# A change to a kernel

A Trainium2 kernel in raw Bass. Each change is traced through the code before it is run; then its result is given, and at the end why.

## The inputs

From the reference program:

~~~python
D_MODEL = 1024
BATCH = 1
SEQ = 256
DEPTH = 1
DEC_BATCH = 8
DEC_SEQ = 1
PAST_LEN = 2048
PAGE_SIZE = 128
POOL_WIDTH = 1024
POOL_WINDOWS = (2, 4, 8, 16)
POOL_GROUPS = len(POOL_WINDOWS)
POOL_GROUP_WIDTH = POOL_WIDTH // POOL_GROUPS
POOL_BUF = max(POOL_WINDOWS) - 1
RET_HEADS = 4
RET_QK_DIM = D_MODEL // RET_HEADS
RET_V_DIM = 2 * D_MODEL // RET_HEADS
RET_QK_WIDTH = RET_HEADS * RET_QK_DIM
RET_V_WIDTH = RET_HEADS * RET_V_DIM
RET_CHUNK = 128
ROPE_BASE = 10000.0
IN_SIZES = (POOL_WIDTH, RET_QK_WIDTH, RET_QK_WIDTH, RET_V_WIDTH, RET_V_WIDTH, D_MODEL, D_MODEL)
IN_WIDTH = sum(IN_SIZES)
IN_SPLITS = tuple(int(s) for s in np.cumsum(IN_SIZES)[:-1])
N_EXPERTS = 32
TOP_K = 4
D_EXPERT = D_MODEL
SWIGLU_LIMIT = 7.0
SWIGLU_ALPHA = 1.702
N_MOD = 6
EPS = 1e-6
kernel_name = "pool_retention_moe_adaln_decode_step"
_drawn_inputs = setup_inputs
def setup_inputs(seed: int = 0) -> dict:
    key = jax.random.key(seed)
    ks = jax.random.split(key, 24)
    f32 = jnp.float32
    D, E, F = D_MODEL, N_EXPERTS, D_EXPERT
    def nrm(k, shape, scale):
        return jax.random.normal(k, shape, f32) * scale
    return {
        "x_prompt": nrm(ks[0], (BATCH, SEQ, D), 1.0),
        "x_sample": nrm(ks[1], (DEC_BATCH, DEC_SEQ, D), 1.0),
        "c_prompt": nrm(ks[2], (BATCH, D), 1.0),
        "c_sample": nrm(ks[3], (DEC_BATCH, D), 1.0),
        "state_pool": nrm(ks[4], (DEPTH, DEC_BATCH, POOL_BUF, POOL_WIDTH), 1.0),
        "state_ret": nrm(ks[5], (DEPTH, DEC_BATCH, RET_HEADS, RET_QK_DIM, RET_V_DIM), 1.0),
        "w_ada": nrm(ks[6], (DEPTH, D, N_MOD * D), 0.5 * D ** -0.5),
        "b_ada": nrm(ks[7], (DEPTH, N_MOD * D), 0.02),
        "norm1_g": 1.0 + nrm(ks[8], (DEPTH, D), 0.1),
        "w_in": nrm(ks[9], (DEPTH, D, IN_WIDTH), D ** -0.5),
        "w_pool": nrm(ks[10], (DEPTH, POOL_GROUPS, POOL_GROUP_WIDTH, POOL_GROUP_WIDTH), POOL_GROUP_WIDTH ** -0.5),
        "pool_scale": 1.0 + nrm(ks[11], (DEPTH, POOL_WIDTH), 0.1),
        "w_up_pool": nrm(ks[12], (DEPTH, POOL_WIDTH, D), POOL_WIDTH ** -0.5),
        "w_up_ret": nrm(ks[13], (DEPTH, RET_V_WIDTH, D), RET_V_WIDTH ** -0.5),
        "w_out": nrm(ks[14], (DEPTH, D, D), D ** -0.5),
        "norm2_g": 1.0 + nrm(ks[15], (DEPTH, D), 0.1),
        "w_router": nrm(ks[16], (DEPTH, D, E), D ** -0.5),
        "b_router": nrm(ks[17], (DEPTH, E), 0.01),
        "w_expert_in": nrm(ks[18], (DEPTH, E, D, 2 * F), D ** -0.5),
        "b_expert_in": nrm(ks[19], (DEPTH, E, 2 * F), 0.01),
        "w_expert_out": nrm(ks[20], (DEPTH, E, F, D), F ** -0.5),
        "b_expert_out": nrm(ks[21], (DEPTH, E, D), 0.01),
        "final_norm_g": 1.0 + nrm(ks[22], (D,), 0.1),
    }
def setup_inputs(seed=0):
    import zlib
    import numpy as np
    out = dict(_drawn_inputs(seed))
    spreads = {}
    factors = {'pool_scale': 2.763, 'b_router': 7.716, 'b_expert_in': 29.991, 'b_expert_out': 36.611}
    for name, (base, spread) in spreads.items():
        noise = np.random.default_rng([zlib.crc32(name.encode()), seed]).standard_normal(out[name].shape)
        drawn = base * np.exp(spread * noise) if base else spread * noise
        out[name] = __import__('jax').numpy.asarray(drawn.astype(out[name].dtype))
    for name, factor in factors.items():
        out[name] = (out[name] * factor).astype(out[name].dtype)
    return out
~~~

## The kernel

This version passes the check below. Parts that the changes do not touch are left out, as marked.

~~~python
from contextlib import ExitStack
import numpy as np
import concourse.bass as bass
from concourse import mybir
F32 = mybir.dt.float32
F32R = mybir.dt.float32r
BF16 = mybir.dt.bfloat16
U32 = mybir.dt.uint32
I32 = mybir.dt.int32
ALU = mybir.AluOpType
ACT = mybir.ActivationFunctionType
AX = mybir.AxisListType.X
P = 128
D = 1024
KC = D // P
TP, TS = 256, 8
T = TP + TS
NB = 1 + TS
COL = 512
HEADS, QK, VD = 4, 256, 512
# ... lines 21 to 29 left out
GROUP = 32
ADA_CHUNKS = 12
ADA_FIRST = 4
ADA_TURNED = (7, 4, 7)
IN_BLOCKS = IN_W // COL
IN_ORDER = (0, 1, 4, 5, 2, 3, 6, 7, 8, 9, 10, 11, 12, 13, 14, 15, 16, 17)
PLAIN = 10
STATE_AT = [(11, 2), (11, 3)] + [(p, j) for p in range(12, 16) for j in range(3)] + [(16, 0), (16, 1)]
# ... lines 38 to 43 stand in the diff
EXT = PAD + TP
POOL_GW = D // len(WINDOWS)
SKIP = 4096.0
SLOTS = 32
SIDES = P // SLOTS
QUARTER = D // SIDES
OVERS = 8
ITEMS = E + T * TOPK // SLOTS
SLOT_STEPS = 2
DUES, BASES = 264, 384
ACC = 4
FED_OUT, FED_SAMPLES, FED_ROWS, FED_ALL = (2, 7, 10), (3, 8), 6, 11
BEGIN_AT = 24
SUM_ROWS, SUM_SAMPLES, SUM_ALL = 5, (2, 4, 6), 7
CHUNKS = 6
GAMMA = [float(np.exp(np.log(np.float32(1) - np.float32(2) ** np.float32(-5 - h)))) for h in range(HEADS)]
TILES = [(0, P), (P, P), (TP, TS)]
# ... lines 61 to 67 stand in the diff
    _at += _w
CONST_W = _at
EARLY_W = CONST["ones"][0] + P
def constant_table():
    t = np.zeros((P, CONST_W), np.float32)
    def put(name, a):
        a = np.asarray(a, np.float32).reshape(a.shape[0], -1)
        t[:a.shape[0], CONST[name][0]:CONST[name][0] + a.shape[1]] = a
# ... lines 76 to 78 left out
    put("cos", np.cos(ang))
    put("sin", np.sin(ang))
    lg = np.log(1.0 - 2.0 ** (-5.0 - np.arange(HEADS)))
    j, i = np.arange(P)[:, None], np.arange(TP)[None, :]
    put("decay", np.stack([np.where(i >= j, np.exp(g * np.maximum(i - j, 0)), 0.0) for g in lg], 1))
    put("kdecay", np.stack([np.exp(g * (TP - 1 - (np.arange(P) + P * a))) for a in range(2) for g in lg], 1))
    put("ident", np.eye(P))
    put("upper", np.triu(np.ones((P, P)), 1))
    put("ones", np.ones((P, P)))
# ... lines 88 to 90 left out
    put("cntinv", np.tile(np.stack([1.0 / np.minimum(w, np.arange(TP) + 1) for w in WINDOWS]).reshape(1, -1), (P, 1)))
# ... lines 92 to 100 left out
def trunk_kernel(nc, x_prompt, x_sample, c_prompt, c_sample, state_pool, state_ret, w_ada, b_ada, norm1_g, w_in,
                 w_pool, pool_scale, w_up_pool, w_up_ret, w_out, norm2_g, w_router, b_router, w_expert_in,
                 b_expert_in, w_expert_out, b_expert_out, final_norm_g, consts,
                 y_prompt, y_sample, new_pool_prompt, new_ret_prompt, new_pool_sample, new_ret_sample):
# ... lines 105 to 107 left out
    with ctx:
        top = [(nc.sbuf_base + 63) // 64 * 64]
        def at(name, shape, offset, dt=F32):
            return nc.alloc_sbuf_tensor_at(name, shape, dt, offset=offset)
        def size(shape, dt=F32):
            return (int(np.prod(shape[1:])) * (2 if dt == BF16 else 4) + 31) // 32 * 32
        def new(name, shape, dt=F32):
            t = at(name, shape, top[0], dt)
            top[0] += size(shape, dt)
            return t
        dead_at = top[0] + 4 * CONST["ones"][0]
# ... lines 119 to 125 left out
        sq_at = top[0]
# ... lines 127 to 129 left out
        dead_end = top[0]
        ring_at = top[0]
        ring = [new(f"ring{s}", [P, KC, COL]) for s in range(RING)]
        work = top[0]
        projT = new("projT", [P, NCH, T])
        h_at = top[0]
        hT = new("hT", [P, KC, T])
        v_at = top[0]
        vtok = new("vtok", [P, 3, HEADS * VD])
        misc = top[0]
        top[0] += 2 * 4096
        c_at = top[0]
        scoresT = new("scoresT", [P, 2, TP + P])
        s_stage_at = top[0]
        s_stage = new("s_stage", [P, 2, VD])
        q_mask = new("q_mask", [P, 2 * HEADS, TS, TS])
        assert top[0] <= nc.sbuf_usable_end, (top[0], nc.sbuf_usable_end)
        xtok = at("xtok", [P, 3, D], v_at)
        rows72 = at("rows72", [72, P], v_at + 12288)
        crow = at("crow", [NB, D], v_at + 12800)
        csil = at("csil", [NB, D], v_at + 16896)
        cT = at("cT", [P, KC, GROUP], c_at)
        gate_at = work + G0 * T * 4
        ext = at("ext", [P, KC, EXT], gate_at)
        sum2 = at("sum2", [P, KC, EXT], gate_at + size([P, KC, EXT]))
        sum4 = at("sum4", [P, 6, EXT], gate_at + 2 * size([P, KC, EXT]))
        spool = at("spool", [TS * BUF, D], gate_at + size([P, KC, EXT]))
        rot_a = at("rot_a", [P, HEADS, T], gate_at)
        rot_b = at("rot_b", [P, HEADS, T], gate_at + size([P, HEADS, T]))
        w_mix = at("w_mix", [P, KC, POOL_GW], gate_at + 16 * T * 4)
        extS = at("extS", [P, KC, TS, 16], gate_at + 23936)
        u_rows = at("u_rows", [BUF + TS, D], gate_at + 28032)
        v_split = at("v_split", [96, HEADS * VD], gate_at + 28 * T * 4, BF16)
        sel_split = at("sel_split", [96, TS * P], sq_at, BF16)
        v_half = at("v_half", [TS, D], gate_at + 25344, BF16)
        vslot = at("vslot", [P, KC, COL], v_at)
        o_rows = at("o_rows", [TS, HEADS * VD], v_at + 16384)
        o_rs = at("o_rs", [P, HEADS, T], v_at + 16384)
        mod_stage = [at("mod_stage0", [P, COL], work)] + [at(f"mod_stage{b}", [P, COL], s_stage_at + 2048 * (b - 1)) for b in (1, 2)]
        b_rows = [at(f"b_rows{b}", [P, COL], misc + 2048 * b) for b in range(2)]
        kdec = at("kdec", [P, 2, D], misc)
        o_sq = [at(f"o_sq{b}", [P, 4, T], misc + b * size([P, 4, T])) for b in range(2)]
        outer = at("outer", [P, 2, 2, VD], misc)
        mergedT = projT[:, K0:K0 + KC, :]
        top[0] = work
        moe_ring = list(ring) + [new(f"moe_ring{s}", [P, KC, COL]) for s in range(RING, CHUNKS)]
# ... lines 176 to 179 left out
        assert top[0] <= work + (G0 + 16) * T * 4
        top[0] = work + (G0 + 16) * T * 4
        xs = at("xs", [P, KC, T], top[0])
# ... lines 183 to 185 left out
        onehot = at("onehot", [P, 3, TOPK, E], top[0])
        act = new("act", [2 * SLOTS, COL])
        product = at("product", [P, 3, TOPK, E], top[0])
        glu_g = new("glu_g", [2 * SLOTS, COL])
        glu_l = new("glu_l", [2 * SLOTS, COL])
        glu_s = new("glu_s", [2 * SLOTS, COL])
        ostage = new("ostage", [SLOTS, D])
        assert top[0] <= h_at
        top[0] = h_at
        sh_first = new("sh_first", [TS, D])
        sh_sample = new("sh_sample", [TS, D])
        lin = at("lin", [2 * SLOTS, COL], h_at)
        assert top[0] <= v_at
        rows_at = top[0] = v_at
        rows = new("rows", [P, 3, D])
        assert top[0] <= v_at + 12544
        top[0] = v_at + 12544
# ... lines 203 to 211 left out
        assert top[0] <= v_at + 14848
        top[0] = v_at + 14848
# ... lines 214 to 218 left out
        slot_rows = new("slot_rows", [P, TP])
        slot_samples = new("slot_samples", [P, SIDES * TS])
        sample_sum = new("sample_sum", [SIDES * TS, QUARTER])
        slot_f = new("slot_f", [P, 1])
        zero_h = new("zero_h", [P, COL], BF16)
        gate_all = new("gate_all", [P, D])
        assert top[0] <= v_at + 27136
# ... lines 226 to 231 stand in the diff
        sw = new("sw", [NB, E])
        up_a = at("up_a", [P, T], top[0])
        up_b = at("up_b", [P, T], top[0] + size([P, T]))
        picked = new("picked", [P, 3, P])
        bias_sel = new("bias_sel", [96, SLOTS], BF16)
        slot_v = new("slot_v", [P, 3, E, 2])
        rankm = new("rankm", [P, 3, E])
# ... lines 239 to 246 left out
        wsum = new("wsum", [P, 3])
        rstd3 = new("rstd3", [P, 3])
        small = new("small", [P, 16])
        maskt = new("maskt", [P, 3, E])
        bias_out = new("bias_out", [96, SLOTS], BF16)
        upper_h = new("upper_h", [P, P], BF16)
        ones_h = new("ones_h", [P, P], BF16)
# ... lines 254 to 259 stand in the diff
        b_half = at("b_half", [96, D], work + G0 * T * 4 + size([96, D]), BF16)
        y_out = [at(f"y_out{t}", [P, D], ring_at + 4096 * t) for t in range(3)]
        y_in = [at(f"y_in{t}", [P, D], rows_at + 4096 * t) for t in range(2)]
        y_sq = [at(f"y_sq{t}", [P, D], ring_at + 12288 + 4096 * t) for t in range(3)]
        ps = ctx.enter_context(nc.psum_tensor("ps", [P, 8, 512], F32))
        def const(name, rows=P):
            a, w = CONST[name]
            return ct[0:rows, a:a + w]
        ident = const("ident")
        ones = const("ones")
# ... lines 270 to 277 left out
        def sem(name):
            return ctx.enter_context(nc.semaphore(name))
# ... lines 280 to 291 left out
        var_ready, std_ready = sem("var_ready"), sem("std_ready")
        ada_ready, ada_staged, ada_turned, mod_ready = sem("ada_ready"), sem("ada_staged"), sem("ada_turned"), sem("mod_ready")
        normed, h_ready = sem("normed"), sem("h_ready")
        in_ready = sem("in_ready")
        even_taken, odd_taken = sem("even_taken"), sem("odd_taken")
        pool_step, pool_done = sem("pool_step"), sem("pool_done")
        tail_turned, tail_copied, tail_stored = sem("tail_turned"), sem("tail_copied"), sem("tail_stored")
        v_turned, v_copied = sem("v_turned"), sem("v_copied")
        rotated, mask_ready = sem("rotated"), sem("mask_ready")
        k_turned, k_copied = sem("k_turned"), sem("k_copied")
        scored, score_taken = sem("scored"), sem("score_taken")
        o_ready, o_taken = sem("o_ready"), sem("o_taken")
        state_ready, state_taken, state_stored = sem("state_ready"), sem("state_taken"), [sem("state_stored0"), sem("state_stored1")]
        v_spread, outer_ready, s_updated = sem("v_spread"), sem("outer_ready"), sem("s_updated")
        so_done = sem("so_done")
        so_rows, so_turned, so_copied = sem("so_rows"), sem("so_turned"), sem("so_copied")
        o_squared, o_added, o_summed = sem("o_squared"), sem("o_added"), sem("o_summed")
        o_normed = sem("o_normed")
        pooled_s = sem("pooled_s")
        mix_ready, mix_taken = sem("mix_ready"), sem("mix_taken")
        up_ready, up_taken = sem("up_ready"), sem("up_taken")
        out_ready, x1_ready = sem("out_ready"), sem("x1_ready")
        dve_step = sem("dve_step")
        route_in, bias_in, mask_sum = sem("route_in"), sem("bias_in"), sem("mask_sum")
# ... lines 316 to 320 left out
        lt_ready, lt_turned, rstd3_ready = sem("lt_ready"), sem("lt_turned"), sem("rstd3_ready")
        rows_ready = sem("rows_ready")
# ... lines 323 to 347 left out
        def spot(i):
            half = slice(4 * (i % 2), 4 * (i % 2) + 4)
# ... lines 350 to 360 left out
        def _(sp):
            def columns(w, c):
                return w.rearrange("(k p) n -> p k n", p=P)[:, :, c * COL:(c + 1) * COL]
# ... lines 364 to 389 left out
            for i in range(shared + 2):
                fetch(i)
            sp.wait_ge(pool_done, 1)
            sp.wait_ge(pooled_s, 1)
            sp.dma_start(w_mix[:], w_pool[0].rearrange("g (c p) n -> p (g c) n", p=P)).then_inc(mix_in, 16)
            sp.wait_ge(in_ready, 4 * (ADA_CHUNKS - ADA_FIRST))
            for i in range(2):
# ... lines 397 to 403 stand in the diff
                fetch(shared - (ADA_CHUNKS - ADA_FIRST) + p)
            ret = [w_up_ret[0, r * D:(r + 1) * D] for r in range(2)]
            for i in range(2):
                sp.wait_ge(st_stored[i], 16 * 2 * TS // SPOTS)
            sp.wait_ge(so_done, TS - 1)
            up(ring[0][:], loaded[0], ret[0], 0)
            sp.wait_ge(in_ready, 4 * (IN_BLOCKS - 1))
# ... lines 411 to 425 left out
            def expert(e, j):
                if j < 4:
                    src = w_expert_in[0, e, 2 * P * j:2 * P * (j + 1)].rearrange("(p a) n -> p (a n)", a=2)
                else:
                    src = w_expert_out[0, e, COL * (j - 4):COL * (j - 3)].rearrange("(p a) n -> p (a n)", a=4)
                sp.dma_start(moe_ring[j][:].rearrange("p k n -> p (k n)"), src).then_inc(moe_loaded[j], 16)
            sp.wait_ge(up_ready, 3 * KC)
            sp.wait_ge(bias_split, 1)
            for j in (1, 2):
                expert(0, j)
            sp.wait_ge(up_taken, 2 * KC)
            for j in (3, 5):
                expert(0, j)
            sp.wait_ge(out_ready, 4)
# ... lines 440 to 445 stand in the diff
                for j in range(CHUNKS):
                    sp.wait_ge(chunk_used[j], due)
                    expert(e, j)
            for t, (t0, n) in enumerate(TILES):
                sp.wait_ge(y_ready, t + 1)
                dst = y_prompt[0, t0:t0 + n] if t < 2 else y_sample[:, 0]
                sp.dma_start(dst, y_out[t][0:n]).then_inc(y_stored, 16)
            sp.wait_ge(y_stored, 48)
            sp.wait_ge(tail_stored, 48)
            for par in range(2):
                sp.wait_ge(state_stored[par], 16 * HEADS)
            for i in range(SPOTS):
                sp.wait_ge(st_stored[i], 16 * 2 * TS // SPOTS)
        @block.tensor
        def _(pe):
            def turn(out, in_):
                return nc.tensor.transpose(out, in_, ident[0:in_.shape[0], 0:in_.shape[0]])
            pe.wait_ge(const_in, 16)
            pe.wait_ge(c_silu, 1)
            for k in range(KC):
                mm = turn(ps[:, 7, k * NB:(k + 1) * NB], csil[:, k * P:(k + 1) * P])
            mm.then_inc(c_turned, 1)
# ... lines 468 to 476 left out
            def sum_squares(base):
                for k in range(KC):
                    pe.wait_ge(sq_ready, base + k + 1)
                    nc.tensor.matmul(ps[:, 6, 0:T], ones, sq[:, k % 2, :], start=(k == 0), stop=(k == KC - 1)).then_inc(sq_summed, 1)
# ... lines 481 to 487 left out
            def ada_rows(at_load, n):
                pe.wait_ge(loaded[slot_of(at_load)], 16 * nth_of(at_load))
                chunk = ada_chunk(at_load, n)
                if n < ADA_FIRST:
                    for j in range(2):
                        k = 2 * n + j
                        for g in range(4):
                            mm = nc.tensor.matmul(ps[GROUP * g:GROUP * (g + 1), 4, :], cT[:, k, :], chunk[:, j, g * COL:(g + 1) * COL],
                                                  start=(k == 0), stop=(k == KC - 1))
                else:
                    k = n - ADA_FIRST
                    for half in range(2):
                        for g in range(4):
                            c = 4 * half + g
                            mm = nc.tensor.matmul(ps[GROUP * g:GROUP * (g + 1), 5 + half, :], cT[:, k, :], chunk[:, c * COL:(c + 1) * COL],
# ... lines 503 to 509 left out
            def tails_turned():
                pe.wait_ge(pool_done, 1)
# ... lines 512 to 515 left out
            def keys_turned():
                pe.wait_ge(rotated, 1)
                for g in range(4):
# ... lines 519 to 523 left out
                    for k in range(4):
                        mm = turn(ps[:, V_TURNED[g], k * P:(k + 1) * P], projT[:, K0 + 4 * hp + k, t * P:(t + 1) * P])
                    mm.then_inc(k_turned, 1)
            def values_turned(first, end):
                for g in range(first, end):
                    c4, t = g // 3, g % 3
                    t0, n = TILES[t]
                    pe.wait_ge(even_taken, 2 * (7 + c4))
                    pe.wait_ge(odd_taken, 2 * (7 + c4))
                    if g < 4:
                        pe.wait_ge(k_copied, 2 * g + 2)
                    elif g < 9:
                        pe.wait_ge(v_copied, g - 3)
                    elif g < 11:
                        pe.wait_ge(o_taken, g - 8)
                    else:
                        pe.wait_ge(state_taken, 1)
                    bank = V_TURNED[g % 4] if g < 9 else (5, 6, 4)[g - 9]
                    for k in range(4):
                        mm = turn(ps[0:n, bank, k * P:(k + 1) * P], projT[:, V0 + 4 * c4 + k, t0:t0 + n])
                    mm.then_inc(v_turned, 1)
            def scores(h):
                if h == 0:
                    pe.wait_ge(rotated, 2)
                    pe.wait_ge(v_copied, 6)
                else:
                    pe.wait_ge(score_taken, 2 * h)
                for t, cols, at0 in ((0, TP, 0), (1, P, TP)):
                    for c in range(2):
                        mm = nc.tensor.matmul(ps[:, 7, at0:at0 + cols], projT[:, K0 + 2 * h + c, t * P:(t + 1) * P],
                                              projT[:, Q0 + 2 * h + c, TP - cols:TP], start=(c == 0), stop=(c == 1))
                mm.then_inc(scored, 1)
            def retained(h, half):
                if half == 0:
                    pe.wait_ge(k_copied, 8)
                    pe.wait_ge(v_copied, 9 if h == 0 else 12)
                    pe.wait_ge(score_taken, 2 * (h + 1))
                elif h == 0:
                    pe.wait_ge(v_copied, 12)
                for c in (2 * half, 2 * half + 1):
                    n = 4 * h + c
# ... lines 565 to 574 stand in the diff
                    mm = nc.tensor.matmul(ps[:, 4, :], kdec[:, t, n * P:(n + 1) * P], vtok[:, t, h * VD:(h + 1) * VD], start=(t == 0), stop=(t == 1))
                mm.then_inc(state_ready, 1)
# ... lines 577 to 583 stand in the diff
                elif n >= 2:
                    pe.wait_ge(outer_ready, 2 * (n - 1))
                nc.tensor.matmul(ps[:, 4 + n % 2, :], sel_split[:, b * P:(b + 1) * P], v_split[:, h * VD:(h + 1) * VD],
                                 start=True, stop=True).then_inc(v_spread, 1)
            def state_rows(b):
                if b == 0:
                    pe.wait_ge(mask_ready, 1)
                    pe.wait_ge(score_taken, 2 * HEADS)
                pe.wait_ge(s_updated, HEADS * (b + 1))
                for c in range(2):
                    for h in range(HEADS):
# ... lines 595 to 613 left out
            def squares_summed(h):
                if h == 0:
                    pe.wait_ge(outer_ready, 2 * TS * HEADS)
                    pe.wait_ge(so_copied, 1)
                pe.wait_ge(o_added, h + 1)
                nc.tensor.matmul(ps[:, 4 + h, 0:T], ones, o_sq[h % 2][:, 0, :], start=True, stop=True).then_inc(o_summed, 1)
# ... lines 620 to 701 left out
            for j in range(2):
                a = (ring[2], ring[1])[j]
                pe.wait_ge(loaded[2 - j], 16 * (slot_loads[2 - j] + 1))
                for m in range(4):
                    bank = up_bank(4 * j + m)
                    for k in range(KC):
                        mm = nc.tensor.matmul(ps[:, bank, 0:T], a[:, k, m * P:(m + 1) * P], projT[:, Q0 + k, :], start=(k == 0), stop=(k == KC - 1))
                    mm.then_inc(up_ready, 1)
            pe.wait_ge(o_normed, 1)
            for j in range(2):
                b0, b1 = ((ring[0], vslot), (ring[2], ring[1]))[j]
                for m in range(4):
                    n = 4 * j + m
                    bank = up_bank(KC + n)
# ... lines 716 to 719 left out
                    for k in range(KC):
                        mm = nc.tensor.matmul(ps[:, bank, 0:T], b0[:, k, m * P:(m + 1) * P], projT[:, V0 + k, :], start=(k == 0), stop=False)
# ... lines 722 to 726 left out
                    for k in range(KC):
                        mm = nc.tensor.matmul(ps[:, bank, 0:T], b1[:, k, m * P:(m + 1) * P], projT[:, V0 + KC + k, :], start=False, stop=(k == KC - 1))
# ... lines 729 to 736 left out
            def scaled_turned(k):
# ... lines 738 to 741 left out
                nc.tensor.matmul(ps[E:2 * E, 6, 0:T], ones[:, 0:E], sq[:, k % 2, :], start=(k == 0), stop=(k == KC - 1)).then_inc(xs_used, 1)
# ... lines 743 to 758 left out
                    for k in range(KC):
                        mm = nc.tensor.matmul(ps[:, 4 + n % 2, 0:T], w[:, k, m * P:(m + 1) * P], mergedT[:, k, :], start=(k == 0), stop=(k == KC - 1))
                    mm.then_inc(out_ready, 1)
                    if n >= 1:
                        scaled_turned(n - 1)
            scaled_turned(KC - 1)
            pe.wait_ge(lt_ready, 1)
# ... lines 766 to 771 stand in the diff
                for k in range(t + 1):
                    mm = nc.tensor.matmul(ps[:, 5, t * E:(t + 1) * E], upper_h[:] if k == t else ones_h[:], mask_h[:, k, :],
                                          start=(k == 0), stop=(k == t))
            mm.then_inc(ranked, 1)
            pe.wait_ge(rows_ready, 2)
            for t in range(3):
                mm = nc.tensor.matmul(ps[0:E, 6, COUNTS:COUNTS + 1], mask_h[:, t, :], ones_h[:, 0:1], start=(t == 0), stop=(t == 2))
            mm.then_inc(counted, 1)
            def ends_counted():
                pe.wait_ge(items_summed, 1)
                for last, table in ((False, "upper"), (True, "ident")):
                    nc.tensor.matmul(ps[:, 6, ENDS:ENDS + E], item_nb[:], const(table, E)[:, 0:E], start=not last, stop=last)
                for last, table in ((False, "upper"), (True, "ident")):
                    mm = nc.tensor.matmul(ps[0:E, 6, END:END + 1], const(table, E)[:, 0:E], item_nb[:, 0:1], start=not last, stop=last)
                mm.then_inc(counted, 1)
            def items_due():
                pe.wait_ge(dues_ready, 1)
                nc.tensor.matmul(ps[:, 1, DUES:DUES + ITEMS + 1], ones[0:E], item_due[:], start=True, stop=True)
# ... lines 790 to 801 left out
            def combine(i):
                pe.wait_ge(sum_fed, FED_OUT[i])
                for t in range(2):
                    for g in range(SIDES):
                        slots = slice(SLOTS * g, SLOTS * (g + 1))
# ... lines 807 to 809 left out
            def gather(q, first=False):
                pe.wait_ge(picked_ready, 3 * q + 3)
                for t, (t0, n) in enumerate(TILES):
                    if first and t < 2:
                        pe.wait_ge(rows_ready, 2 * t + 2)
# ... lines 815 to 831 left out
            def side(bank, g):
                return ps[SLOTS * g:SLOTS * (g + 1), bank, :]
            def biases(q):
                pe.wait_ge(bias_sel_ready, q + 1)
                pe.wait_ge(hidden_taken, 2 * q + 2)
                for g in range(SIDES):
                    nc.tensor.matmul(side(0, g), bias_sel[:], bsplit[:, g * COL:(g + 1) * COL], start=True, stop=False)
            def hidden(j, e):
                pe.wait_ge(moe_loaded[j], e * 16 + 16)
                w = moe_ring[j][:].rearrange("p k n -> p (k n)").rearrange("p (a n) -> p a n", a=2)
                for a in range(2):
                    for g in range(SIDES):
                        mm = nc.tensor.matmul(side(0, g), xgT[:, a, j * SLOTS:(j + 1) * SLOTS], w[:, a, g * COL:(g + 1) * COL],
# ... lines 845 to 852 left out
            def outward(q, e):
# ... lines 854 to 856 left out
                    nc.tensor.matmul(side(2, g)[:, 0:QUARTER], bias_out[:], bsplit_out[:, g * QUARTER:(g + 1) * QUARTER], start=True, stop=False)
                pe.wait_ge(act_taken, q + 1)
                for h in range(2):
                    pe.wait_ge(moe_loaded[4 + h], e * 16 + 16)
                    w = moe_ring[4 + h][:].rearrange("p k n -> p (k n)").rearrange("p (a n) -> p a n", a=4)
                    for a in range(4):
                        for g in range(SIDES):
# ... lines 864 to 872 stand in the diff
            items_due()
            hidden(1, 0)
            pe.wait_ge(routes_ready, 1)
            pick(0, None)
            hidden(2, 0)
            prev = pe.value_load(last_i[0:1, 0:1], min_val=E - 2, max_val=ITEMS - 2)
            second = pe.value_load(item_i[0:1, 1:2], min_val=0, max_val=E - 1)
# ... lines 880 to 884 left out
            def item(q, kept=False):
# ... lines 886 to 888 left out
                biases(q)
# ... lines 890 to 897 left out
                if kept:
# ... lines 899 to 910 left out
            biases(prev + 1)
# ... lines 912 to 936 left out
        def _(act_e):
# ... lines 938 to 947 left out
            for k in range(KC):
                act_e.wait_ge(x_turned, k + 1)
                nc.scalar.copy(xT[:, k, :], ps[:, k % 4, 0:T]).then_inc(x_copied, 1)
# ... lines 951 to 962 left out
            act_e.wait_ge(x_copied, KC)
            squares(0)
            for g in range(2):
                act_e.wait_ge(pool_turned, g + 1)
                for k in range(4):
                    mv = nc.scalar.copy(extS[:, 4 * g + k, :, 0:BUF], ps[:, 2 + g, k * 120:(k + 1) * 120].rearrange("p (b t) -> p b t", t=BUF))
                mv.then_inc(pool_copied, 1)
# ... lines 970 to 980 stand in the diff
                    c4, t = g // 3, g % 3
# ... lines 982 to 988 stand in the diff
                    nc.scalar.copy(projT[:, V0 + n, 0:TP], ps[:, 5 + n % 2, 0:TP]).then_inc(o_taken, 1)
            def make_outer(n):
                h, b = n % HEADS, n // HEADS
                act_e.wait_ge(v_spread, n + 1)
                if n >= 2:
                    act_e.wait_ge(s_updated, n - 1)
                for c in range(2):
                    nc.scalar.activation(outer[:, n % 2, c, :], ps[:, 4 + n % 2, :], ACT.Copy,
                                         scale=projT[:, K0 + 2 * h + c, TP + b:TP + b + 1]).then_inc(outer_ready, 1)
            def take_mixed(n):
# ... lines 999 to 1001 left out
                nc.scalar.activation(projT[:, Q0 + n, :], ps[:, 6, 0:T], ACT.Copy, scale=vecT[:, 64 + n:65 + n]).then_inc(mix_taken, 1)
# ... lines 1003 to 1008 left out
            for p in range(IN_BLOCKS):
                first = 4 * IN_ORDER[p]
                if p == PLAIN:
                    act_e.wait_ge(pool_done, 1)
                    act_e.wait_ge(rotated, 2)
# ... lines 1014 to 1017 left out
                for j in range(4):
                    if p < PLAIN and j % 2 == 0:
                        act_e.wait_ge(in_ready, 4 * p + j + 1)
                        nc.scalar.copy(projT[:, first + j, :], ps[:, j, 0:T]).then_inc(even_taken, 1)
# ... lines 1022 to 1050 left out
            for k in range(KC):
                act_e.wait_ge(x1_ready, k + 1)
                if k >= 2:
                    act_e.wait_ge(xs_used, k - 1)
                nc.scalar.activation(xs[:, k, 0:TP], xT[:, k, 0:TP], ACT.Copy, scale=scale2[:, k, 0:1]).then_inc(xs_ready, 1)
                nc.scalar.activation(sq[:, k % 2, :], xT[:, k, :], ACT.Square).then_inc(sq_ready, 1)
            act_e.wait_ge(var_ready, 3)
            nc.scalar.activation(rstd3[:], rstd3[:], ACT.Sqrt).then_inc(std_ready, 1)
            act_e.wait_ge(rstd3_ready, 1)
# ... lines 1060 to 1065 stand in the diff
            def take_gathered(q):
                act_e.wait_ge(xg_turned, q + 1)
                nc.scalar.copy(xgT[:].rearrange("p a s -> p (a s)"), ps[:, 3, 0:2 * P]).then_inc(xgT_ready, 1)
            def squash(q, last=False):
                act_e.wait_ge(chunk_used[3], q + 1)
                nc.scalar.copy(lin[:], ps[2 * SLOTS:P, 0, :]).then_inc(lin_ready, 1)
                act_e.wait_ge(lin_ready, q + 1)
                act_e.sem_inc(hidden_taken, 1)
# ... lines 1074 to 1077 left out
            def take_hidden(q):
                act_e.wait_ge(act_turned, q + 1)
                nc.scalar.copy(actT[:].rearrange("p a s -> p (a s)"), ps[:, 3, 2 * P:2 * P + 8 * SLOTS]).then_inc(act_taken, 1)
            def take_outward(q):
# ... lines 1082 to 1084 left out
                for g in range(SIDES):
                    side = slice(SLOTS * g, SLOTS * (g + 1))
                    mv = nc.scalar.activation(ostage[:, g * QUARTER:(g + 1) * QUARTER], ps[side, 2, 0:QUARTER], ACT.Copy, scale=slots_w[side, bass.ds(q, 1)])
                mv.then_inc(eo_taken, 1)
            take_gathered(0)
            def take_scaled(q):
                act_e.wait_ge(chunk_used[5], q + 1)
                act_e.wait_ge(slots_taken, SLOT_STEPS * q + SLOT_STEPS)
                nc.scalar.activation(out_rows[:], ps[:, 2, 0:QUARTER], ACT.Copy, scale=slots_w[:, bass.ds(q, 1)]).then_inc(eo_taken, 1)
# ... lines 1094 to 1125 left out
        def _(dve):
# ... lines 1127 to 1173 left out
            def rotate(first, scale):
                v = projT[:, first:first + KC, :].rearrange("p (h c) t -> p h c t", c=2)
                x1, x2 = v[:, :, 0, :], v[:, :, 1, :]
                cos, sin = over(const("cos"), HEADS), over(const("sin"), HEADS)
                stt(rot_a[:], x2, scale, sin, ALU.mult, ALU.mult).then_inc(dve_step, 1)
                stt(rot_b[:], x1, scale, sin, ALU.mult, ALU.mult).then_inc(dve_step, 1)
                done[0] += 2
                dve.wait_ge(dve_step, done[0])
                stt(x1, x1, scale, cos, ALU.mult, ALU.mult).then_inc(dve_step, 1)
                stt(x2, x2, scale, cos, ALU.mult, ALU.mult).then_inc(dve_step, 1)
# ... lines 1184 to 1189 left out
                dve.sem_inc(rotated, 1)
# ... lines 1191 to 1194 left out
            dve.wait_ge(pool_done, 1)
            dve.wait_ge(even_taken, 8)
            dve.wait_ge(odd_taken, 8)
            rotate(K0, float(QK) ** -0.5)
# ... lines 1199 to 1223 left out
            for g in range(2):
                dve.wait_ge(tail_turned, g + 1)
                cp(u_rows[:, g * COL:(g + 1) * COL], ps[0:BUF + TS, 5 + g, :]).then_inc(tail_copied, 1)
            take_block(8, 3)
            take_block(9, 1)
            def take_scores(h):
# ... lines 1230 to 1232 left out
                dec = const("decay")[:, h * TP:(h + 1) * TP]
                tt(scoresT[:, h % 2, 0:TP], ps[:, 7, 0:TP], dec, ALU.mult).then_inc(score_taken, 1)
                tt(scoresT[:, h % 2, TP:TP + P], ps[:, 7, TP:TP + P], dec[:, 0:P], ALU.mult).then_inc(score_taken, 1)
            def take_state(n):
                dve.wait_ge(state_ready, n + 1)
                if n >= 2:
                    dve.wait_ge(state_stored[n % 2], 16 * (n // 2))
                cp(s_stage[:, n % 2, :], ps[:, 4, :]).then_inc(state_taken, 1)
            def split_high(i):
                rest, high = vtok[0:TS, 2, i * D:(i + 1) * D], v_split[0:TS, i * D:(i + 1) * D]
                if i == 0:
                    dve.wait_ge(split_prepared, 2)
                    dve.wait_ge(v_copied, 12)
# ... lines 1246 to 1248 left out
            def split_low(i):
                rest, cols = vtok[0:TS, 2, i * D:(i + 1) * D], slice(i * D, (i + 1) * D)
                step(cp(v_split[GROUP:GROUP + TS, cols], v_half[:]))
                step(tt(rest, rest, v_half[:], ALU.subtract))
                step(cp(v_split[2 * GROUP:2 * GROUP + TS, cols], rest))
# ... lines 1254 to 1257 left out
            take_state(0)
            take_scores(1)
            take_state(1)
            take_state(2)
            split_high(0)
            take_scores(2)
            take_state(3)
            split_low(0)
            take_state(4)
# ... lines 1267 to 1274 stand in the diff
                if n % 2 == 0:
                    dve.wait_ge(st_loaded[i % SPOTS], 16 * (i // SPOTS + 1))
                dve.wait_ge(outer_ready, 2 * (n + 1))
# ... lines 1278 to 1284 stand in the diff
            dve.wait_ge(so_turned, 1)
            cp(projT[:, V0:V0 + 16, TP:T], ps[:, 6, 0:16 * TS].rearrange("p (c t) -> p c t", t=TS)).then_inc(so_copied, 1)
            for h in range(HEADS):
                dve.wait_ge(o_squared, h + 1)
                step(tt(o_sq[h % 2][:, 0:2, :], o_sq[h % 2][:, 0:2, :], o_sq[h % 2][:, 2:4, :], ALU.add))
                tt(o_sq[h % 2][:, 0, :], o_sq[h % 2][:, 0, :], o_sq[h % 2][:, 1, :], ALU.add).then_inc(o_added, 1)
            dve.wait_ge(o_summed, HEADS)
            ts(o_rs[:], ps[:, 4:8, 0:T], 1.0 / VD, EPS, ALU.mult, ALU.add).then_inc(var_ready, 1)
# ... lines 1293 to 1314 left out
            for n in range(KC):
# ... lines 1316 to 1322 left out
                elif n == 2:
                    step(cp(upper_h[:], const("upper")))
                    step(cp(ones_h[:], ones))
# ... lines 1326 to 1372 left out
            for h in range(2):
                cols = slice(h * COL, (h + 1) * COL)
                stt(rows[0:TS, 2, cols], ps[0:TS, (7, 4)[h], :], rstd3[0:TS, 2:3], sh_sample[:, cols], ALU.mult, ALU.add).then_inc(last_rows_ready, 1)
# ... lines 1376 to 1378 left out
            step(ts(item_nb[:], ones[0:E], item_n[:, 0:1], 1.0, ALU.mult, ALU.add))
# ... lines 1380 to 1427 left out
            take_slots(0, slice(0, 1))
# ... lines 1429 to 1435 left out
            def spread_slots(q):
                step(cp(slot_f[:], slots_u[:, bass.ds(q, 1)]))
                for g in range(SIDES):
                    side = slice(SLOTS * g, SLOTS * (g + 1))
# ... lines 1440 to 1491 left out
        def _(pool):
# ... lines 1493 to 1500 left out
            for g in range(8):
                pool.dma_start(b_rows[g // 4][GROUP * (g % 4):GROUP * (g % 4 + 1)],
                               b_ada[:, 2 * D + g * COL:2 * D + (g + 1) * COL].broadcast_to([GROUP, COL])).then_inc(rows_biased, 16)
# ... lines 1504 to 1515 left out
            for g, sums in enumerate((sum2[:, 0:2], sum4[:, 0:2], sum2[:, 4:6], sum4[:, 4:6])):
                w = sums[:, :, PAD:EXT]
                step(tt(w, w, over(const("cntinv")[:, g * TP:(g + 1) * TP], 2), ALU.mult))
                step(tt(projT[:, U0 + 2 * g:U0 + 2 * g + 2, 0:TP], w, ext[:, 2 * g:2 * g + 2, PAD:EXT], ALU.subtract))
            pool.sem_inc(pool_done, 1)
            pool.dma_start(new_pool_sample[0, :, 0:BUF - 1], state_pool[0, :, 1:BUF]).then_inc(tail_stored, 16)
            pool.wait_ge(tail_copied, 2)
            pool.dma_start(new_pool_prompt[0, 0], u_rows[0:BUF]).then_inc(tail_stored, 16)
            pool.dma_start(new_pool_sample[0, :, BUF - 1], u_rows[BUF:BUF + TS]).then_inc(tail_stored, 16)
            pool.wait_ge(ada_staged, 3)
            for g in range(4):
                kind, half = g // 2, g % 2
                pool.dma_start(kept_rows[kind, :, half * COL:(half + 1) * COL], mod_stage[1 + kind][GROUP * (2 + half):GROUP * (2 + half) + NB]).then_inc(rows_kept, 16)
            pool.wait_ge(tail_stored, 48)
# ... lines 1530 to 1536 stand in the diff
                b, hp = i // 2, i % 2
                pool.wait_ge(s_updated, 2 * i + 2)
                pool.dma_start(new_ret_sample[0, b, 2 * hp:2 * hp + 2].rearrange("h (c p) v -> p (h c) v", p=P), spot(i)).then_inc(st_stored[i % SPOTS], 16)
            pool.wait_ge(rows_kept, 64)
            pool.wait_ge(in_ready, 4 * IN_BLOCKS)
            pool.dma_start(sh_first[:], kept_rows[0, 0:1].broadcast_to([TS, D])).then_inc(rows_back, 16)
            for g in range(SIDES):
                pool.dma_start(sh_q[SLOTS * g:SLOTS * (g + 1)], kept_rows[0, 0:1, g * QUARTER:(g + 1) * QUARTER].broadcast_to([SLOTS, QUARTER])).then_inc(rows_back, 16)
# ... lines 1545 to 1562 left out
                step(cp(dst[64:96], full[64:96]))
            pool.sem_inc(bias_split, 1)
            step(nc.gpsimd.memset(b_full[:, 0:11 * P], 0.0))
            for i in range(2):
                pool.dma_start(moe_rows.rearrange("t n -> (t n)").rearrange("(p i n) -> p i n", p=96, i=2)[:, i, :], b_full[:, 0:11 * P]).then_inc(moe_cleared, 16)
            pool.wait_ge(moe_cleared, 32)
            pool.sem_inc(rows_free, 1)
            pool.wait_ge(mask_sum, 1)
# ... lines 1571 to 1576 stand in the diff
            for g in range(SIDES):
                cols = slice(g * QUARTER, (g + 1) * QUARTER)
                pool.dma_start(gate_side[SLOTS * g:SLOTS * (g + 1)], kept_rows[1, 0:1, cols].broadcast_to([SLOTS, QUARTER])).then_inc(gates_in, 16)
                pool.dma_start(gate_sample[TS * g:TS * (g + 1)], kept_rows[1, 1:NB, cols]).then_inc(gates_in, 16)
            prev = pool.value_load(last_i[0:1, 0:1], min_val=E - 2, max_val=ITEMS - 2)
            def bias_column(dst, e, ready):
                column = const("eye96", 96)[:, bass.ds(e, 1)]
# ... lines 1584 to 1627 left out
_OUTS = [(1, TP, D), (TS, 1, D), (1, 1, BUF, D), (1, 1, HEADS, QK, VD), (1, TS, BUF, D), (1, TS, HEADS, QK, VD)]
# ... lines 1629 to 1644 left out
~~~

## The check

Each version is built for the chip and then run in the instruction-level simulator with its race detector on. The run must end, and the outputs must be finite and agree with the reference within bounds. A version can fail by a data race, a semaphore race, a deadlock, NaN or inf, wrong values, a read of memory that it has not written, or a refusal by the build. The simulator fills memory that was never written with NaN and refuses most reads of bytes that still belong to an earlier tile.

## Change 1, to the kernel above

~~~diff
--- before.py
+++ after.py
@@ -38,6 +38,7 @@
 HEADS_AT = {(9, 3): (0,), (10, 1): (1, 2), (10, 2): (3,), (10, 3): (4,), (11, 0): (5, 6), (11, 1): (7,)}
 SCORES_AT = {(9, 2): 0, (9, 3): 1, (10, 2): 2, (10, 3): 3}
 SPOTS = 4
+EARLY_STATES = 6
 V_TURNED = (4, 7, 5, 6)
 RING = 3
 PAD = 16
@@ -61,7 +62,7 @@
 CONST = {}
 _at = 0
 for _name, _w in [("ident", P), ("iota", P), ("selc", T), ("iota3", 3 * E), ("slotval", 3), ("over", 8), ("eye96", 36),
-                  ("ones", P), ("upper", P), ("cos", T), ("sin", T), ("decay", HEADS * TP), ("kdecay", 2 * HEADS),
+                  ("ones", P), ("upper", P), ("align", 1), ("cos", T), ("sin", T), ("decay", HEADS * TP), ("kdecay", 2 * HEADS),
                   ("sel", TS * P), ("eye8", TS * TS), ("cntinv", 4 * TP),
                   ("slot", P), ("skip", 1)]:
     CONST[_name] = (_at, _w)
@@ -226,6 +227,7 @@
         top[0] = v_at + 27136
         sample_rows = new("sample_rows", [SIDES * TS, QUARTER])
         top[0] = v_at + 27136 + size([NB, D])
+        late_at = top[0]
         g_final = new("g_final", [P, D])
         lt = new("lt", [2 * E, 3 * P])
         rb = new("rb", [P, 3, E])
@@ -254,6 +256,10 @@
         mask_h = new("mask_h", [P, 3, E], BF16)
         sh_q = new("sh_q", [P, QUARTER])
         assert top[0] <= nc.sbuf_usable_end, (top[0], nc.sbuf_usable_end)
+        ct_at = dead_at - 4 * CONST["ones"][0]
+        kdec_late = at("kdec_late", [P, 2, QK], ct_at + 4 * CONST["cos"][0])
+        v_late = at("v_late", [P, 2, VD], ct_at + 4 * CONST["cntinv"][0])
+        late_stage = at("late_stage", [P, 2, VD], late_at)
         b_full = at("b_full", [96, 2 * D], v_at + 16384)
         b_full_out = at("b_full_out", [96, D], work + (G0 + 16) * T * 4)
         b_part = at("b_part", [96, D], work + G0 * T * 4)
@@ -397,7 +403,7 @@
                 fetch_state(i)
             for p in range(PLAIN, PLAIN + 3):
                 fetch(shared - (ADA_CHUNKS - ADA_FIRST) + p)
-            sp.wait_ge(state_ready, 2 * HEADS)
+            sp.wait_ge(state_ready, EARLY_STATES)
             for p, first, end in ((13, 2, 4), (14, 4, 7), (15, 7, 10), (16, 10, 13), (17, 13, 16)):
                 for i in range(first, end):
                     fetch_state(i)
@@ -440,6 +446,9 @@
             expert(0, 0)
             sp.wait_ge(out_ready, KC)
             expert(0, 4)
+            for n in range(EARLY_STATES, 2 * HEADS):
+                sp.wait_ge(state_taken, n + 1)
+                sp.dma_start(new_ret_prompt[0, 0, n // 2, (n % 2) * P:(n % 2 + 1) * P], late_stage[:, n % 2, :]).then_inc(state_stored[n % 2], 16)
             sp.wait_ge(dues_ready, 1)
             for e in range(1, E):
                 due = sp.value_load(cum_i[0:1, e - 1:e], min_val=1, max_val=ITEMS)
@@ -565,10 +574,13 @@
                     if n >= 2:
                         pe.wait_ge(o_taken, n - 1)
                     cols = slice(h * VD + c * P, h * VD + (c + 1) * P)
-                    nc.tensor.matmul(ps[:, 5 + n % 2, 0:TP], vtok[:, 0, cols], scoresT[:, h % 2, 0:TP], start=True, stop=True)
-                    nc.tensor.matmul(ps[:, 5 + n % 2, P:TP], vtok[:, 1, cols], scoresT[:, h % 2, TP:TP + P],
+                    v0, v1 = [v_late[:, t, c * P:(c + 1) * P] if h == HEADS - 1 else vtok[:, t, cols] for t in range(2)]
+                    nc.tensor.matmul(ps[:, 5 + n % 2, 0:TP], v0, scoresT[:, h % 2, 0:TP], start=True, stop=True)
+                    nc.tensor.matmul(ps[:, 5 + n % 2, P:TP], v1, scoresT[:, h % 2, TP:TP + P],
                                      start=False, stop=True, skip_group_check=True).then_inc(o_ready, 1)
                 n = 2 * h + half
+                if n >= EARLY_STATES:
+                    return
                 if n >= 1:
                     pe.wait_ge(state_taken, n)
                 for t in range(2):
@@ -577,7 +589,7 @@
             def spread(n):
                 b, h = n // HEADS, n % HEADS
                 if n == 0:
-                    pe.wait_ge(state_taken, 2 * HEADS)
+                    pe.wait_ge(state_taken, EARLY_STATES)
                     pe.wait_ge(o_taken, 16)
                     pe.wait_ge(split_prepared, 2)
                     pe.wait_ge(values_split, 2)
@@ -766,6 +778,14 @@
             for t in range(3):
                 mm = turn(ps[:, 5, t * 2 * E:(t + 1) * 2 * E], lt[:, t * P:(t + 1) * P])
             mm.then_inc(lt_turned, 1)
+            for bank, cols in ((6, slice(0, 2 * P)), (5, slice(2 * P, 4 * P))):
+                for t in range(2):
+                    mm = nc.tensor.matmul(ps[:, bank, 2 * P:4 * P], kdec_late[:, t, 0:P], v_late[:, t, cols], start=(t == 0), stop=(t == 1))
+            mm.then_inc(state_ready, 1)
+            pe.wait_ge(rows_ready, 1)
+            for t in range(2):
+                mm = nc.tensor.matmul(ps[:, 0, :], kdec_late[:, t, P:2 * P], v_late[:, t, :], start=(t == 0), stop=(t == 1))
+            mm.then_inc(state_ready, 1)
             COUNTS, ENDS, END = 0, 1, 1 + E
             pe.wait_ge(mask_sum, 1)
             for t in range(3):
@@ -864,9 +884,10 @@
                             mm = nc.tensor.matmul(side(2, g)[:, 0:QUARTER], actT[:, a, h * SLOTS:(h + 1) * SLOTS], w[:, a, g * QUARTER:(g + 1) * QUARTER],
                                                   start=False, stop=(h == 1 and a == 3))
                     mm.then_inc(chunk_used[4 + h], 1)
+            pe.wait_ge(state_taken, 2 * HEADS)
+            biases(0)
             gather(0, True)
             ends_counted()
-            biases(0)
             turn_gathered(0)
             pe.wait_ge(xgT_ready, 1)
             hidden(0, 0)
@@ -970,11 +991,13 @@
             modulate(hT, scale1, 0, 1)
             def take_keys():
                 act_e.wait_ge(late_const, 16)
+                act_e.wait_ge(rotated, 2)
                 for g in range(4):
                     t, hp = g // 2, g % 2
                     act_e.wait_ge(k_turned, g + 1)
                     for h in (2 * hp, 2 * hp + 1):
-                        nc.scalar.activation(kdec[:, t, h * QK:(h + 1) * QK], ps[:, V_TURNED[g], (h % 2) * QK:(h % 2 + 1) * QK], ACT.Copy,
+                        kept = kdec_late[:, t, :] if h == HEADS - 1 else kdec[:, t, h * QK:(h + 1) * QK]
+                        nc.scalar.activation(kept, ps[:, V_TURNED[g], (h % 2) * QK:(h % 2 + 1) * QK], ACT.Copy,
                                              scale=const("kdecay")[:, t * HEADS + h:t * HEADS + h + 1]).then_inc(k_copied, 1)
             def take_values(first, end):
                 for g in range(first, end):
@@ -982,7 +1005,10 @@
                     n = TILES[t][1]
                     bank = V_TURNED[g % 4] if g < 9 else (5, 6, 4)[g - 9]
                     act_e.wait_ge(v_turned, g + 1)
-                    nc.scalar.copy(vtok[0:n, t, c4 * COL:(c4 + 1) * COL], ps[0:n, bank, :]).then_inc(v_copied, 1)
+                    if g == 9:
+                        act_e.wait_ge(pool_done, 1)
+                    kept = v_late[:, t, :] if c4 == HEADS - 1 and t < 2 else vtok[0:n, t, c4 * COL:(c4 + 1) * COL]
+                    nc.scalar.copy(kept, ps[0:n, bank, :]).then_inc(v_copied, 1)
             def take_retained(first):
                 for n in (first, first + 1):
                     act_e.wait_ge(o_ready, n + 1)
@@ -1060,6 +1086,11 @@
             for t in range(2):
                 for h in range(2):
                     nc.scalar.activation(rows[:, t, h * COL:(h + 1) * COL], ps[:, 2 * t + h, :], ACT.Copy, scale=rstd3[:, t:t + 1]).then_inc(rows_ready, 1)
+            act_e.wait_ge(state_ready, EARLY_STATES + 1)
+            nc.scalar.copy(late_stage[:, 0, 0:2 * P], ps[:, 6, 2 * P:4 * P])
+            nc.scalar.copy(late_stage[:, 0, 2 * P:4 * P], ps[:, 5, 2 * P:4 * P]).then_inc(state_taken, 1)
+            act_e.wait_ge(state_ready, EARLY_STATES + 2)
+            nc.scalar.copy(late_stage[:, 1, :], ps[:, 0, :]).then_inc(state_taken, 1)
             act_e.wait_ge(exp_in, 1)
             nc.scalar.activation(wk[:], wk[:], ACT.Exp).then_inc(exp_out, 1)
             act_e.sem_inc(eo_taken, 1)
@@ -1267,8 +1298,6 @@
             take_scores(3)
             take_state(5)
             split_high(1)
-            take_state(6)
-            take_state(7)
             split_low(1)
             for n in range(TS * HEADS):
                 i, h = n // 2, n % HEADS
@@ -1278,7 +1307,7 @@
                 at_h = spot(i)[:, 2 * (n % 2):2 * (n % 2) + 2, :]
                 stt(at_h, at_h, GAMMA[h], outer[:, n % 2], ALU.mult, ALU.add).then_inc(s_updated, 1)
             for par in range(2):
-                dve.wait_ge(state_stored[par], 16 * HEADS)
+                dve.wait_ge(state_stored[par], 16 * EARLY_STATES // 2)
             dve.wait_ge(so_done, TS)
             for h in range(HEADS):
                 cp(o_rows[:, h * VD:(h + 1) * VD], ps[GROUP * h:GROUP * h + TS, 7, :]).then_inc(so_rows, 1)
@@ -1530,7 +1559,7 @@
             pool.wait_ge(pooled_s, 1)
             nc.gpsimd.memset(v_split[:], 0.0).then_inc(split_prepared, 1)
             cp(sel_split[:], const("sel", 96)).then_inc(split_prepared, 1)
-            for n in range(2 * HEADS):
+            for n in range(EARLY_STATES):
                 pool.wait_ge(state_taken, n + 1)
                 pool.dma_start(new_ret_prompt[0, 0, n // 2, (n % 2) * P:(n % 2 + 1) * P], s_stage[:, n % 2, :]).then_inc(state_stored[n % 2], 16)
             for i in range(2 * TS):
@@ -1571,6 +1600,8 @@
             first = const("eye96", 96)[:, 0:1].broadcast_to([96, SLOTS])
             cp(bias_sel[:], first).then_inc(bias_sel_ready, 1)
             cp(bias_out[:], first).then_inc(out_bias_ready, 1)
+            for par in range(2):
+                pool.wait_ge(state_stored[par], 16 * HEADS)
             pool.wait_ge(routes_ready, 1)
             pool.dma_start(g_final[:], final_norm_g.unsqueeze(0).broadcast_to([P, D])).then_inc(late_in, 16)
             pool.dma_start(gate_all[:], kept_rows[1, 0:1].broadcast_to([P, D])).then_inc(late_in, 16)
~~~

### Trace

1. The diff, hunk by hunk.
 - `EARLY_STATES = 6` is new.
 - A one-column constant `"align"` goes in before `cos`.
 - `late_at` marks the offset of `g_final`.
 - `kdec_late`, `v_late` and `late_stage` are overlays on cos/sin, on cntinv and on `g_final`.
 - SP waits `state_ready` 6 where it waited 8, and later stores states 6 and 7 from `late_stage`.
 - PE: `retained(3, ..)` reads `v_late` and makes no state. `spread(0)` waits `state_taken` 6. States 6 and 7 are computed after `lt_turned`, in banks 6, 5 and 0. `biases(0)` moves ahead of `gather(0, True)`, behind `state_taken` 8.
 - ACT: head 3's keys and values go to the late buffers, behind added waits on `rotated` and `pool_done`. ACT also copies states 6 and 7 out.
 - DVE drops `take_state(6)` and `take_state(7)` and waits `state_stored` 48.
 - Pool stores six states and waits for 64 per parity before loading `g_final`.

2. Constant offsets. ident 128, iota 128, selc 264, iota3 96, slotval 3, over 8 and eye96 36 put `ones` at 663. Then `upper` is at 791, `align` at 919, `cos` at 920, `sin` at 1184, `decay` at 1448, `kdecay` at 2472, `sel` at 2480, `eye8` at 3504 and `cntinv` at 3568. `kdec_late` is 512 words, columns 920 to 1431, which ends before `decay`. `v_late` is 1024 words, exactly cntinv's 3568 to 4591. The byte offsets 3680 and 14272 are both multiples of 32. The table grows from 4720 to 4721 words, so 32 bytes after rounding; the total cannot be formed from the printed lines.

3. Could a cos or sin reader still be running when ACT writes `kdec_late`? `rotate` reads both, then does `dve.sem_inc(rotated, 1)`, once for K and once for Q. ACT now has `act_e.wait_ge(rotated, 2)`. The constant load is behind it through `late_const`, 16, and `kdecay` at 2472 is outside the write. No reader remains.

4. Could that wait deadlock? Q's rotation needs the Q blocks, p = 4 and 5 of `IN_ORDER`, whose even columns ACT takes. The call of `take_keys` and the second `rotate` are in left-out lines. The printed lines have `values_turned` needing `even_taken` 14, `scores(0)` at (9, 2) needing `rotated` 2, and ACT waiting for `rotated` 2 at p = 10. No cycle appears in them, but the placement stays unseen.

5. `v_late`: g = 9, 10 and 11 have c4 = 3. For t = 0 and 1 the copy goes to `v_late`, and g = 11 stays in `vtok[0:8, 2]`, where the splits read it. The printed cntinv reader is Pool, which finishes before `pool.sem_inc(pool_done, 1)`, and g == 9 waits for that. PE reads after `v_copied` 12: `retained(1, 0)` already needs 12, so head 3 is covered.

6. SP's wait of 8 becomes 6. State 5 comes from `retained(2, 1)`, the last state read of `vtok[:, 0:2]` and of `kdec`; `retained(3, ..)` reads `v_late` and `scoresT`. Scores 3 are issued at (10, 3), before n = 5 at (11, 0), and matmuls complete in program order. `outer` overlays `kdec`; ACT writes it after `v_spread`, and PE's first spread waits `state_taken` 6 and `o_taken` 16, so both `kdec` and bank 5 are free. The body of `spot` is left out.

7. Semaphore totals. `state_ready` goes to 6 on PE, then 7 and 8. `state_taken` gets 6 from DVE and 2 from ACT. `state_stored[par]` gets 3 DMAs from Pool, which is 48, then one from SP, which is 64. Can DVE's wait for 48 be met by SP's increment? SP stores only after `state_taken` 7, which needs `lt_ready`, far behind that DVE wait in the data flow. Pool's wait for 64 and SP's final `16 * HEADS` match. The first of ACT's two copies for state 6 carries no increment; ScalarE is strict FIFO and the second copy's completion carries it.

8. `late_stage` is 4096 bytes at v_at + 31232, the size of `g_final`. Below it lie the end of `outer` and `o_sq`, and part of `scoresT`; their readers finish before normalisation, hence before `lt_ready`. Pool's `g_final` DMA comes after both parities reach 64, so SP's two reads have landed. SP reaches those stores after `out_ready` 8, and Pool does not hold SP back there in the printed lines.

9. PSUM addresses. Bank 6 columns 256:512 touch columns 256 to 263 of the router sums. PE has passed `lt_ready`, the signal that `lt` has been filled from them. Bank 5 columns 256:512 touch the last eight of output block 7, whose `x1_ready` precedes its turned copy. The `lt` turns occupy 0:192 and the ranks 0:96, disjoint from 256:512. Counts and ends in bank 6 use 0 to 32. Each state group starts and stops before the next begins. A `start` clears bits but not data, so the `lt` values in bank 5 stay readable.

10. Bank 0 still holds the rows for t = 0, h = 0. `pe.wait_ge(rows_ready, 1)` follows ACT's copy of it. Does ACT reach that copy without PE? It needs `var_ready` 3, `std_ready` and `rstd3_ready`, fed from `lt_turned`, which PE has already signalled. Whether DVE first waits for `ranked` is in left-out lines; nothing printed says so. After the copy, `state_taken` 8 precedes `biases(0)`, which overwrites bank 0.

11. Are shared banks ordered? PE signals `lt_turned` and then writes bank 5's other half while DVE may read 0:192. ACT reads bank 5's upper half while PE writes ranks after only `mask_sum`; bank 6 has the same shape with the counts. PSUM in the Trainium skill says two engines in one bank and quadrant collide even at disjoint columns. So this is a real hardware hazard. At byte level every pair is disjoint, and whether the detector works by bank is not shown. The passing layout packs unrelated results into one bank (`DUES, BASES = 264, 384` in bank 1, two halves of bank 3), which hints at separation by columns without proving it.

12. Late tenants of the `dead_at` to `dead_end` area could overwrite `v_late`, but any such would be in left-out lines. `ones` and `upper` are still read by `ends_counted` and `items_due`, so a tenant at `dead_at` itself has to come later than states 6 and 7.

13. Weighing. Every printed byte-level dependence is closed. The riskiest new access is the write of bank 5 columns 256:512 right after `lt_turned`, closed only by column disjointness; a bank-granular detector would call it a race. Next come the unseen placement of `take_keys` and any unseen dead-area tenants. The forecast is a pass, with the bank conflict as the main alternative.

Verdict before the run: it passes the check (chance of passing: 60 in 100).

### Result

The version failed with a data race.

~~~text
PsumBankConflict: PSUM bank conflict (core 0): DVE READ(ps) and the earlier PE WRITE(ps) both use PSUM bank 5, partitions 0-31, and nothing orders them: the earlier instruction is PE instruction #1311 and engine DVE is only synchronized with PE instructions through #1307.
Prior Instruction I-2635 :  PE Matmult out=[dt.float32@ps_set+2816:[[4096, 128], [1, 256]]] in=[dt.float32@v_late_168_set+768:[[1024, 128], [1, 256]], dt.float32@kdec_late_167_set+256:[[512, 128], [1, 128]]] start_tensor_calc=False stop_tensor_calc=True tile_size=(128, 128) tile_position=(0, 0)  update:S[state_ready]++1
Current Instruction I-4683 : DVE TensorScalarPtr wait:S[lt_turned]>=1 out=[dt.float32@rstd3_159_set:[[3, 128], [1, 3]]] in=[dt.float32@ps_set+2592:[[4096, 128], [64, 3]], 0.0009765625, 0.000001] op0=AluOpType.mult reverse0=False op1=AluOpType.add reverse1=False apply_transpose=False is_tensor_scalar_addr=False is_scalar_tensor_tensor=False is_tensor_tensor_scan=False negate_second_output=False  update:S[var_ready]++1
~~~

## Trying a fix

Steps 9 and 11 place the fault: PE #1311 writes bank 5 columns 256:512 of state 6 while DVE, synchronized through #1307, reads `lt` sums there for `rstd3`. States need banks to themselves; 0 and 1, freed by `rows_ready`, also spare the later ranks and counts.

~~~diff
--- before.py
+++ after.py
@@ -779,12 +779,9 @@
                 mm = turn(ps[:, 5, t * 2 * E:(t + 1) * 2 * E], lt[:, t * P:(t + 1) * P])
             mm.then_inc(lt_turned, 1)
-            for bank, cols in ((6, slice(0, 2 * P)), (5, slice(2 * P, 4 * P))):
+            for n in range(2):
+                pe.wait_ge(rows_ready, n + 1)
                 for t in range(2):
-                    mm = nc.tensor.matmul(ps[:, bank, 2 * P:4 * P], kdec_late[:, t, 0:P], v_late[:, t, cols], start=(t == 0), stop=(t == 1))
-            mm.then_inc(state_ready, 1)
-            pe.wait_ge(rows_ready, 1)
-            for t in range(2):
-                mm = nc.tensor.matmul(ps[:, 0, :], kdec_late[:, t, P:2 * P], v_late[:, t, :], start=(t == 0), stop=(t == 1))
-            mm.then_inc(state_ready, 1)
+                    mm = nc.tensor.matmul(ps[:, n, :], kdec_late[:, t, n * P:(n + 1) * P], v_late[:, t, :], start=(t == 0), stop=(t == 1))
+                mm.then_inc(state_ready, 1)
             COUNTS, ENDS, END = 0, 1, 1 + E
             pe.wait_ge(mask_sum, 1)
@@ -1088,8 +1085,7 @@
                     nc.scalar.activation(rows[:, t, h * COL:(h + 1) * COL], ps[:, 2 * t + h, :], ACT.Copy, scale=rstd3[:, t:t + 1]).then_inc(rows_ready, 1)
             act_e.wait_ge(state_ready, EARLY_STATES + 1)
-            nc.scalar.copy(late_stage[:, 0, 0:2 * P], ps[:, 6, 2 * P:4 * P])
-            nc.scalar.copy(late_stage[:, 0, 2 * P:4 * P], ps[:, 5, 2 * P:4 * P]).then_inc(state_taken, 1)
+            nc.scalar.copy(late_stage[:, 0, :], ps[:, 0, :]).then_inc(state_taken, 1)
             act_e.wait_ge(state_ready, EARLY_STATES + 2)
-            nc.scalar.copy(late_stage[:, 1, :], ps[:, 0, :]).then_inc(state_taken, 1)
+            nc.scalar.copy(late_stage[:, 1, :], ps[:, 1, :]).then_inc(state_taken, 1)
             act_e.wait_ge(exp_in, 1)
             nc.scalar.activation(wk[:], wk[:], ACT.Exp).then_inc(exp_out, 1)
~~~

Each state waits for ACT's copy out of its bank, and `state_taken` 8 holds back `biases(0)` and `gather(0, True)`. Ranks and counts keep banks 5 and 6 without state traffic. Semaphore totals and SBUF sizes stay the same. State 6 is now read later, so an unseen tenant over `v_late` or `kdec_late`, or an unseen wait behind `biases(0)`, may still fail the run; a pass is more likely. Chance of passing: 68 in 100.

The patched version stopped with an error in the simulator.

~~~text
RuntimeError: Attempt to update semaphore #162 state_stored0 but it's being used by a software dma
~~~

### A second try, on top of the first

The first try's cause held: the bank 5 conflict is gone, and a fault that it hid now shows. The message refuses an update of semaphore #162, `state_stored0`, because a software DMA uses it. Pool stores states 0, 2 and 4 with `pool.dma_start(...).then_inc(state_stored[n % 2], 16)`, which is SWDGE. The SP loop that change 1 added stores state 6 on the same semaphore with `sp.dma_start`, which is HWDGE; 6 % 2 = 0. State 7 would repeat this on `state_stored[1]`. A semaphore that a software DMA uses needs DMAs of one kind. Pool already has to wait for both parities to reach 16 * HEADS = 64 before it loads `g_final`, so issuing states 6 and 7 there, after `state_taken`, mends both without a new semaphore or a changed count.

~~~diff
--- before.py
+++ after.py
@@ -447,7 +447,4 @@
             sp.wait_ge(out_ready, KC)
             expert(0, 4)
-            for n in range(EARLY_STATES, 2 * HEADS):
-                sp.wait_ge(state_taken, n + 1)
-                sp.dma_start(new_ret_prompt[0, 0, n // 2, (n % 2) * P:(n % 2 + 1) * P], late_stage[:, n % 2, :]).then_inc(state_stored[n % 2], 16)
             sp.wait_ge(dues_ready, 1)
             for e in range(1, E):
@@ -1597,4 +1594,7 @@
             cp(bias_sel[:], first).then_inc(bias_sel_ready, 1)
             cp(bias_out[:], first).then_inc(out_bias_ready, 1)
+            for n in range(EARLY_STATES, 2 * HEADS):
+                pool.wait_ge(state_taken, n + 1)
+                pool.dma_start(new_ret_prompt[0, 0, n // 2, (n % 2) * P:(n % 2 + 1) * P], late_stage[:, n % 2, :]).then_inc(state_stored[n % 2], 16)
             for par in range(2):
                 pool.wait_ge(state_stored[par], 16 * HEADS)
~~~

Every `state_stored` increment now comes from Pool: three early and one late per parity, 48 and then 64. The late ones follow `state_taken`, hence `lt_ready` and DVE's wait for 48. Pool was already held at this point until both stores had landed, so no new cycle arises. No space changes. Any unseen tenants over the late buffers and what `biases(0)` waits for remain the risk, and a pass stays likelier. Chance of passing: 74 in 100.

The patched version passed the check.

The run confirms that banks 0 and 1 and Pool's stores pass; it was not made on a chip. The patch cures both faults. It gives up starting state 6 before `rows_ready` 1, holds the ranks behind `rows_ready` 2 where 1 sufficed, and drops change 1's stores from SP. No run tested moving `biases(0)` alone. The first try's "States need banks to themselves" asks too much: results may share a bank if a wait orders the engines that use it. The waits of `biases(0)` are printed, against the second try's wording; what raises `hidden_taken` to the 2 that it needs is left out, and so are the possible tenants over the late buffers, so those risks were guesses.

## Why change 1 failed

The Trainium skill's PSUM page decides by bank and 32-partition quadrant, not address. Before the change PE's next bank 5 write, the ranks, waited for `mask_sum`. A TensorE write coinciding with a VectorE read is measured there as a collision error and wrong read data, even at disjoint columns.

The second rule is the simulator's: a semaphore used by a software DMA takes no hardware DMA's update. Before the change Pool issued every prompt-state store.

The trace in hindsight. Step 11 found the exact pair, then set it aside because "whether the detector works by bank is not shown". But the check's own text has the race detector on, and the skill page states the hazard by bank. Its contrary hint, `DUES, BASES = 264, 384`, shows only that results share a bank, not that two engines use one without a semaphore between them. Step 13 repeated the error: "closed only by column disjointness" closes nothing between two engines in one bank and quadrant of PSUM.

Step 9 checked columns and earlier tenants but not the engine that reads bank 5 next. Step 11's second suspicion also held on the printed lines: ACT's copies of banks 5 and 6 against ranks and counts. The patched version has neither.

Step 7 counted three DMAs from Pool and one from SP on each `state_stored[par]` and found that the totals match. They do, but it did not ask whether DMAs of both kinds may update one semaphore.

The space and offset numbers of steps 2 and 8 recount correctly. Step 9 has a slip that did no harm: `END` is `1 + E`, so with 32 experts the counts and ends in bank 6 use columns 0 to 33, not 0 to 32.

To carry over. When a matmul is added to spare columns of a PSUM bank, list every other engine that may still read or write any column of that bank and quadrant, and require a wait between them; disjoint columns order nothing. When a DMA moves to another issuing engine, check too which kind of DMA its semaphore already serves.
